# A change to a kernel

A Trainium2 kernel in raw Bass. Each change is traced through the code before it is run; then its result is given, and at the end why.

## The inputs

From the reference program:

~~~python
D_MODEL = 1024
BATCH = 1
SEQ = 512
DEPTH = 1
DEC_BATCH = 8
DEC_SEQ = 4
PAST_LEN = 2048
PAGE_SIZE = 128
ATT_HEADS = 8
ATT_KV_HEADS = 2
ATT_HEAD_DIM = 64
ATT_GROUP = ATT_HEADS // ATT_KV_HEADS
WINDOW = 128
ROPE_THETA = 10000.0
DN_HEADS = 4
DN_HEAD_DIM = 128
CONV_WIDTH = 4
DN_CHUNK = 64
MEM_LEN = 256
X_HEADS = 4
X_HEAD_DIM = D_MODEL // X_HEADS
N_KEYS = 128
N_EXPERTS = N_KEYS * N_KEYS
PEER_HEADS = 8
PEER_QDIM = 256
PEER_TOPK = 16
PEER_BLOCK = 128
LN_EPS = 1e-5
RMS_EPS = 1e-6
NEG_INF = -1e30
DEEPNORM_ALPHA = (2 * DEPTH) ** 0.25
DEEPNORM_BETA = (8 * DEPTH) ** -0.25
ATT_Q = ATT_HEADS * ATT_HEAD_DIM
ATT_KV = ATT_KV_HEADS * ATT_HEAD_DIM
DN_W = DN_HEADS * DN_HEAD_DIM
MIX_WIDTH = ATT_Q + DN_W
CONV_CH = 3 * DN_W
IN_SIZES = (ATT_Q, ATT_KV, ATT_KV, CONV_CH, DN_HEADS, DN_HEADS, DN_W)
IN_SPLITS = tuple(int(s) for s in np.cumsum(IN_SIZES)[:-1])
kernel_name = 'hymba_swa_gdn_peer_step'
~~~

The reference program's inputs, by name, type and shape:

~~~text
x_prompt: float32 [1, 512, 1024]
x_sample: float32 [8, 4, 1024]
cache_swa_k: float32 [1, 8, 128, 2, 64]
cache_swa_v: float32 [1, 8, 128, 2, 64]
state_dn: float32 [1, 8, 4, 128, 128]
state_dn_conv: float32 [1, 8, 3, 1536]
cache_mem_k: float32 [1, 8, 256, 4, 256]
cache_mem_v: float32 [1, 8, 256, 4, 256]
mem_prompt: float32 [1, 256, 1024]
w_in: float32 [1, 1024, 2824]
w_conv: float32 [1, 4, 1536]
dn_a_log: float32 [1, 4]
dn_dt_bias: float32 [1, 4]
dn_norm_g: float32 [1, 128]
attn_sinks: float32 [1, 8]
w_o: float32 [1, 1024, 1024]
ln1_g: float32 [1, 1024]
ln1_b: float32 [1, 1024]
w_cq: float32 [1, 1024, 1024]
w_ck: float32 [1, 1024, 1024]
w_cv: float32 [1, 1024, 1024]
w_co: float32 [1, 1024, 1024]
ln2_g: float32 [1, 1024]
ln2_b: float32 [1, 1024]
w_pq: float32 [1, 1024, 8, 256]
peer_keys1: float32 [1, 128, 128]
peer_keys2: float32 [1, 128, 128]
peer_u: float32 [1, 16384, 1024]
peer_v: float32 [1, 16384, 1024]
ln3_g: float32 [1, 1024]
ln3_b: float32 [1, 1024]
~~~

## The kernel

This version passes the check below. Parts that the changes do not touch are left out, as marked.

~~~python
from contextlib import ExitStack
import concourse.bass as bass
from concourse import mybir
F32 = mybir.dt.float32
F32R = mybir.dt.float32r
U32 = mybir.dt.uint32
ALU = mybir.AluOpType
ACT = mybir.ActivationFunctionType
AX = mybir.AxisListType.X
P = 128
D = 1024
KD = D // P
SEQ = 512
NB, NL = 8, 4
SAMP = NB * NL
TOK = SEQ + SAMP
HALF = TOK // 2
NT = 5
ROWS = [P, P, P, P, SAMP]
ALPHA = 2.0 ** 0.25
# ... lines 21 to 23 left out
XH = 4
NK = 128
PH, TOPK = 8, 16
LN_EPS, RMS_EPS = 1e-5, 1e-6
# ... lines 28 to 38 left out
K_ID = _cols(P)
K_SWA = _cols(2 * P)
K_SMP = _cols(P + SAMP)
K_UT = _cols(P)
K_ONE = _cols(P)
K_UTS = _cols(SAMP)
K_ONES = _cols(SAMP)
# ... lines 46 to 48 left out
K_IOTA = _cols(NK)
K_COS = _cols(NT * 32)
K_SIN = _cols(NT * 32)
K_HEAD = _cols(P)
K_SEL = _cols(SAMP)
# ... lines 54 to 56 left out
A_X = A_CST + K_N
A_XT = A_X + NT * D
A_FREE = A_XT + KD * TOK
# ... lines 60 to 104 left out
def words(c, at, *shape, rows=P):
    n = 1
    for s in shape:
        n *= s
    start = max(x for x in c.tensors if x <= at)
    v = c.tensors[start][0:rows, at - start:at - start + n]
    return shaped(v, *shape)
def shaped(v, *shape):
    if len(shape) == 1:
        return v
    names = "abcd"[:len(shape)]
    return v.rearrange(f"p ({' '.join(names)}) -> p {' '.join(names)}", **dict(zip(names, shape)))
def cst(c, at, n, rows=P):
    return c.tensors[0][0:rows, A_CST + at:A_CST + at + n]
def over(ap, axis, shape):
    return ap.unsqueeze(axis).broadcast_to(shape)
def bank(c, i, n=512, rows=P):
    return c.ps[0:rows, 512 * i:512 * i + n]
def tile_cols(n):
    return slice(P * n, P * n + ROWS[n])
HI, LO = 0, 1
QUADS = P // SAMP
def plain(ap):
    return ap.bitcast(F32)
def rounded(c, name, at, *shape):
    n = 1
    for s in shape:
        n *= s
    base = c.nc.lookup_mloc(c.tensors[0]).addr
    return shaped(c.nc.alloc_sbuf_tensor_at(name, [P, n], F32R, offset=base + 4 * at, align_bytes=16)[:, :], *shape)
# ... lines 135 to 139 left out
        ins = pe.matmul(out, w[LO], m[HI], start=False, stop=stop and k == last)
    return ins
def turn_x(pe, c, n, h, o):
    xa, ident, r = words(c, A_X, NT, D), cst(c, K_ID, P), ROWS[n]
    for j in range(4):
        k = 4 * h + j
        ins = pe.transpose(bank(c, o)[:, r * j:r * j + r], xa[0:r, n, P * k:P * k + P], ident[0:r, 0:r])
# ... lines 147 to 155 left out
A_PXL = A_HC + CCH * PADW
A_RING = A_PXL + KD * TOK
W_RING = 3
PIECE = 2 * P
SLOT = KD * (PIECE + 8)
assert A_RING + 2 * W_RING * SLOT <= ARENA
PIECES = [(C_CONV + PIECE * i, PIECE) for i in range(6)] + [(C_Q, PIECE), (C_Q + PIECE, PIECE), (C_K, PIECE)]
PIECES += [(C_B, PIECE + 8), (C_Z + PIECE, PIECE)]
CONV_PIECES, KV_PIECE = 6, 8
A_MIX = A_CT + NT * CONV
# ... lines 166 to 191 left out
    xa = words(c, A_X, NT, D)
    xh, xl = rounded(c, "projected_x_high", A_XT, KD, TOK), rounded(c, "projected_x_low", A_PXL, KD, TOK)
# ... lines 194 to 199 left out
    raw = [words(c, A_RING + SLOT * i, SLOT) for i in range(W_RING)]
    low = [rounded(c, f"w_in_low{i}", A_RING + SLOT * i, SLOT) for i in range(W_RING)]
# ... lines 202 to 205 left out
    ident = cst(c, K_ID, P)
    plan = projection_plan()
    last = {item[1]: g for g, item in enumerate(plan)}
    first = {item[1]: g for g, item in reversed(list(enumerate(plan)))}
# ... lines 210 to 215 left out
    w_hi, w_lo, x_lo = c.sem("w_in_high_set"), c.sem("w_in_low_set"), c.sem("proj_x_low_set")
# ... lines 217 to 446 left out
    ident = cst(c, K_ID, P)
# ... lines 448 to 468 left out
    stored = c.sem("window_stored")
# ... lines 470 to 835 left out
def phase_delta(c):
# ... lines 837 to 848 left out
    at = [A_SM3]
# ... lines 850 to 858 left out
    ms, eps = small(NT, 4), small(1)
    def unit(base, n, rows=P):
# ... lines 861 to 869 left out
    ident = cst(c, K_ID, P)
# ... lines 871 to 884 left out
    stored = s("delta_stored")
# ... lines 886 to 890 left out
    with nc.Block(no_gpsimd_drain=True) as block:
# ... lines 892 to 1079 left out
        def _(v):
            step = c.dve_step.on(v)
            def rows(n, a, k, scale, out, heads=4):
# ... lines 1083 to 1213 left out
        def _(pool):
            def rows(n, a, scale, k, src=None):
# ... lines 1216 to 1238 left out
class LayerNorm:
    def __init__(self, c, name, gain_bias, at):
        self.c, self.xa, self.gb = c, words(c, A_X, NT, D), gain_bias
        self.stats, self.mean_var = words(c, at, NT, 12), words(c, at + NT * 12, NT, 2)
        self.gb_in, self.var_set, self.std_set, self.normed = (c.sem(name + x) for x in ("_gain_in", "_var_set", "_std_set", "_tile_done"))
# ... lines 1244 to 1247 left out
    def statistics(self, v, step, n):
        r = ROWS[n]
        st, mv = self.stats[0:r, n].rearrange("p (h s) -> p h s", h=2), self.mean_var[0:r, n]
        for h in range(2):
            ins = v.bn_stats(st[:, h], self.xa[0:r, n, 512 * h:512 * h + 512])
        step(ins)
        step(v.bn_aggr(mv, self.stats[0:r, n]))
        v.tensor_scalar(mv[:, 1:2], mv[:, 1:2], LN_EPS, None, ALU.add).then_inc(self.var_set, 1)
    def root(self, act, n):
# ... lines 1257 to 1274 left out
M_XL = M_G + 2 * D
# ... lines 1276 to 1287 left out
X_CO_LOW = [(0, M_WOH + 4 * D, 4), (4, M_XL, 4)]
# ... lines 1289 to 1297 left out
SPLIT = 2 * P
# ... lines 1299 to 1303 left out
def phase_cross(c):
    nc, d = c.nc, c.dram
    xa, xt, mix = words(c, A_X, NT, D), words(c, A_XT, KD, TOK), words(c, A_MIX, NT, D)
    sample_mix = words(c, A_MIX + 4 * D, 4, SAMP)
    xh, xl = rounded(c, "x_high", A_XT, KD, TOK), rounded(c, "x_low", M_XL, KD, TOK)
# ... lines 1309 to 1315 left out
    for k0, at, n in X_CO_LOW:
        raw, low = words(c, at, n, D), rounded(c, f"w_co_low{k0}", at, n, D)
        for k in range(n):
            w_co[k0 + k], w_col[k0 + k] = raw[:, k], low[:, k]
    for k0, at, n in X_CO_HIGH:
# ... lines 1321 to 1328 left out
    ident = cst(c, K_ID, P)
# ... lines 1330 to 1332 left out
    scale = (D // XH) ** -0.5
    rows = "(k p) c -> p k c"
    halves = (slice(0, SPLIT), slice(SPLIT, TOK))
# ... lines 1336 to 1339 left out
    mix_turned, x_hi, x_lo = s("mix_turned"), s("x_high_set"), s("x_low_set")
    out, resid, mk_turned, mk_out = s("mix_out_done"), s("mix_residual_set"), s("mem_k_turned"), s("mem_k_turned_out")
# ... lines 1342 to 1347 left out
    k_in, v_in = [s(f"mem_k_in{i}") for i in range(2)], [s(f"mem_v_in{b}") for b in range(NB)]
# ... lines 1349 to 1363 left out
    with nc.Block(no_gpsimd_drain=True) as block:
        @block.sync
        def _(sp):
# ... lines 1367 to 1377 left out
            def load_co(i):
                k0, at, n = X_CO_LOW[i]
# ... lines 1380 to 1410 left out
        def _(pe):
# ... lines 1412 to 1453 left out
            def query(i):
                ch, half = i % KD, i // KD
                cols = halves[half]
# ... lines 1457 to 1462 left out
                part = slice(P * (ch % 2), P * (ch % 2) + P)
# ... lines 1464 to 1584 left out
        def _(act):
# ... lines 1586 to 1620 left out
            for i in range(2 * KD):
                cols = halves[i // KD]
# ... lines 1623 to 1626 left out
            def exps(n, b0):
# ... lines 1628 to 1631 left out
                for h in range(XH):
                    ins = act.activation(pr[0:r, n % 2, h], bank(c, b0 + h // 2, 512, r)[:, MEM * (h % 2):MEM * (h % 2) + MEM], ACT.Exp,
                                         bias=mx[0:r, n, h:h + 1], scale=scale, accum_out=sums[0:r, n, h:h + 1])
# ... lines 1635 to 1694 left out
        def _(v):
            step = c.dve_step.on(v)
            def low_turned(no, h, n, o):
                r = ROWS[n]
                v.wait_ge(x_hi, no + 1)
                cols = tile_cols(n)
# ... lines 1701 to 1709 left out
            def residual(n):
                r = ROWS[n]
                for h in range(2):
                    v.wait_ge(out, 2 * n + h + 1)
                    x = xa[0:r, n, 512 * h:512 * h + 512]
                    v.scalar_tensor_tensor(x, x, ALPHA, bank(c, out_bank(n, h), 512, r), ALU.mult, ALU.add).then_inc(resid, 1)
                v.wait_ge(resid, 2 * n + 2)
                ln.statistics(v, step, n)
# ... lines 1718 to 1782 left out
            ps = pts.rearrange("p h m t -> p (h m) t")
# ... lines 1784 to 1802 left out
            v.tensor_tensor(ol[:, :, SEQ:TOK], bank(c, 4, KD * SAMP).rearrange("p (c t) -> p c t", c=KD), plain(xh[:, :, SEQ:TOK]),
                            ALU.subtract).then_inc(o_lo, 1)
# ... lines 1805 to 1810 left out
F_SC = A_FREE
F_SC_END = F_SC + NT * 16 * NK
# ... lines 1813 to 1818 left out
def phase_scores(c):
# ... lines 1820 to 1824 left out
    ident = cst(c, K_ID, P)
# ... lines 1826 to 1828 left out
    x_hi, x_lo, w_hi, w_lo = s("x2_high_set"), s("x2_low_set"), s("w_pq_high_set"), s("w_pq_low_set")
    q_done, q_out, scored, score_out = s("peer_q_done"), s("peer_q_out"), s("peer_scored"), s("peer_scores_out")
    PAIRS = 3
    with nc.Block(no_gpsimd_drain=True) as block:
# ... lines 1833 to 1842 left out
        def _(pe):
# ... lines 1844 to 1847 left out
            pe.wait_ge(x_lo, KD)
            def queries(h):
                pe.wait_ge(w_lo, h + 1)
                for i in range(4):
# ... lines 1852 to 1855 left out
                    cols = slice(HALF * half, HALF * half + HALF)
# ... lines 1857 to 1877 left out
        def _(act):
            for k in range(KD):
                act.copy(xr[:, HI, k], xt[:, k]).then_inc(x_hi, 1)
            act.wait_ge(keys_turned, 1)
            act.copy(keyt[:], bank(c, 7, 2 * NK).rearrange("p (i k) -> p i k", i=2)).then_inc(keys_out, 1)
            def split(h):
# ... lines 1884 to 1886 left out
                act.copy(wr[:, h % 2, HI], w[:, h % 4]).then_inc(w_hi, 1)
# ... lines 1888 to 1903 left out
        def _(v):
            for k in range(KD):
                v.wait_ge(x_hi, k + 1)
                v.tensor_tensor(xr[:, LO, k], xt[:, k], plain(xr[:, HI, k]), ALU.subtract).then_inc(x_lo, 1)
            def split(h):
                v.wait_ge(w_hi, h + 1)
                v.tensor_tensor(wr[:, h % 2, LO], w[:, h % 4], plain(wr[:, h % 2, HI]), ALU.subtract).then_inc(w_lo, 1)
# ... lines 1911 to 1922 left out
TG = 32
GT = 3
DN = SEQ - P
OCT = 8
BF16 = mybir.dt.bfloat16
DENSE = DN // P
NTG = DN // TG
UG = 2
# ... lines 1931 to 1937 stand in the diff
ROWSETS = PAIRS_EACH + PAIRS
WIDE = 10 * 8
H_U = F_SC_END
H_R = H_U + 2 * UG * D
H_E = H_R + 2 * D
H_T = H_E
H_V = H_E + PH * 256
# ... lines 1945 to 1947 left out
H_HOT = H_X + D
H_END = H_HOT + D
H_G = A_XT
H_C = H_G + 2 * UG * DN
H_RX = H_C + PH * WIDE
P_IDS = A_FREE - 2 * ROWSETS
# ... lines 1954 to 1959 stand in the diff
RING = len(SLOTS)
def after(eng, sem, n):
    if not isinstance(n, int) or n > 0:
        eng.wait_ge(sem, n)
UNROLL = 2
def span(eng, first, stop, body):
    assert (stop - first) % UNROLL == 0
    with eng.Fori(first, stop - UNROLL + 1, UNROLL) as i:
        body(i, first % 2)
        for more in range(1, UNROLL):
            body(i + more, (first + more) % 2)
def looped(eng, first, stop, last, body):
    for i in range(first):
        body(i, i % 2)
    span(eng, first, stop, body)
    for i in range(stop, last):
# ... lines 1976 to 1984 stand in the diff
    xa, sc = words(c, A_X, NT, D), words(c, F_SC, NT, 16, NK)
    u, hid = words(c, H_U, 2, UG, D), words(c, H_G, 2, UG, DN)
    utr = shaped(c.utr[:, :], 2, 2, KD, P)
    best, where, keys16 = words(c, H_V, 16, 16), words(c, H_V + 256, 256).bitcast(U32), words(c, H_V + 512, 128).bitcast(BF16)
# ... lines 1989 to 1996 left out
    firm = plain(c.hot[:, :])
    hot2, gated = [firm[:, 0:OCT * P], firm[:, 2 * OCT * P:3 * OCT * P]], [firm[:, OCT * P:2 * OCT * P], words(c, H_HOT, OCT * P)]
    gst = [words(c, a, NK, TG) for a in F_GST]
    ident, iota, one_head = cst(c, K_ID, P), cst(c, K_IOTA, NK), cst(c, K_HEAD, P)
    xs, ring = words(c, H_X, D), [words(c, a, D) for a in SLOTS]
    small = plain(c.gate_hi[:, :])
# ... lines 2003 to 2009 stand in the diff
    hot_set, hot_first, made, gkept = s("gated_one_hots_set"), s("first_one_hots_set"), s("gates_made"), s("gates_kept")
    xs_in, ids_set, exp_s, gelu_s = s("sample_x_in"), s("expert_ids_set"), s("gathered_gate_exps"), s("gathered_gelu")
    row_in, row_used, gated_s = [s(f"expert_row_in{i}") for i in range(RING)], s("expert_row_used"), s("gathered_gates_set")
    u_rows = d.peer_u[0].rearrange("(b a) d -> a b d", a=P)
    def token_groups(eng, group, tokens):
# ... lines 2015 to 2021 stand in the diff
        @block.sync
        def _(sp):
            def load(q, slot):
                after(sp, turned, q * UG - UG)
                sp.dma_start(u[:, slot], u_rows[:, bass.ds(q * UG, UG)]).then_inc(u_in[slot], 16)
            def group(q, slot, b):
                if b == 0:
                    if not isinstance(q, int) or q + 1 < NQ:
                        load(q + 1, 1 - slot)
                else:
                    if not isinstance(q, int) or q > 0:
                        store(q - 1, 1 - slot)
            def store(q, slot):
                sp.wait_ge(gelu_done, q * UG + UG)
                sp.dma_start(c.hidden_dram[:, bass.ds(q * UG, UG), 0:DN], hid[:, slot]).then_inc(hid_stored[slot], 16)
            def store_gates(tg, slot):
                sp.wait_ge(gkept, tg * QG + QG)
                sp.dma_start(c.gates_dram[:, bass.ds(tg, 1)].rearrange("p g k t -> p (g k) t"), gst[slot]).then_inc(gates_stored[slot], 16)
            def tokens(tg, slot, j):
                if j == 1 and (not isinstance(tg, int) or tg > 0):
                    store_gates(tg - 1, 1 - slot)
# ... lines 2043 to 2055 stand in the diff
                after(pe, ut_low, n - 1)
                for k in range(KD):
                    ins = pe.transpose(bank(c, 4 * b, D)[:, P * k:P * k + P], u[:, slot, b, P * k:P * k + P], ident)
                ins.then_inc(turned, 1)
# ... lines 2060 to 2072 left out
            def nothing():
                pass
            def group(q, slot, b, between=nothing, afterwards=nothing):
                n = q * UG + b
                if b == 0:
                    turn(n + 1, slot, 1)
                elif not isinstance(q, int) or q + 1 < NQ:
                    pe.wait_ge(u_in[1 - slot], loads(q + 1, 1 - slot))
                    turn(n + 1, 1 - slot, 0)
                hidden(n, b, between, afterwards)
            def tokens(tg, i):
                g = tg * QG + i
                slot, first = i // 2 % 2, i % 2 * 4
                if first == 0:
                    pe.wait_ge(hot_set, tg * (QG // 2) + (i // 2 + 1))
                after(pe, gkept, g - 1)
                for t in range(4):
                    cols = slice(P * (first + t), P * (first + t) + P)
                    ins = pe.matmul(bank(c, 6 + i % 2)[:, P * t:P * t + P], hot2[slot][:, cols], gated[slot][:, cols], start=True, stop=True)
                ins.then_inc(made, 1)
            def sums_of_gates():
                pe.wait_ge(exps, 1)
# ... lines 2095 to 2101 stand in the diff
                    pe.wait_ge(pairs_out, n - 1)
# ... lines 2103 to 2116 stand in the diff
                after(act, hid_done, n - 1)
                act.wait_ge(turned, n + 1)
                act.copy(utr[:, b, HI], bank(c, 4 * b, D).rearrange("p (k a) -> p k a", k=KD)).then_inc(ut_kept, 1)
            def group(q, slot, b):
                n = q * UG + b
                if b == 0 or not isinstance(q, int) or q + 1 < NQ:
                    keep(n + 1, 1 - b)
                if b == 0:
                    after(act, hid_stored[slot], loads(q, slot) - 16)
                act.wait_ge(hid_done, n + 1)
                act.activation(hid[:, slot, b], bank(c, 2 + b, DN), ACT.Gelu_apprx_tanh).then_inc(gelu_done, 1)
            def both(q, slot):
                for b in range(UG):
                    group(q, slot, b)
            def tokens(tg, slot, j):
                if j == 0:
                    after(act, gates_stored[slot], loads(tg, slot) - 16)
                for i in range(EACH * j, EACH * j + EACH):
# ... lines 2135 to 2155 stand in the diff
        def _(pool):
            pool.wait_ge(ids_set, 1)
            for no in range(ROWSETS):
                i = no % RING
# ... lines 2160 to 2162 left out
                pool.indirect_dma_start(out=ring[i], out_offset=None, in_=d.peer_u[0],
                                        in_offset=bass.IndirectOffsetOnAxis(ap=ids[:, no:no + 1], axis=0)).then_inc(row_in[i], 16)
        @block.vector
        def _(v):
            step = c.dve_step.on(v)
            lows, dots, spent = [0], [0], [0.0, 0.0]
            def low():
                n = lows[0]
                v.wait_ge(ut_kept, n + 1)
                v.tensor_tensor(utr[:, n % 2, LO], bank(c, 4 * (n % 2), D).rearrange("p (k a) -> p k a", k=KD), plain(utr[:, n % 2, HI]),
                                ALU.subtract).then_inc(ut_low, 1)
                lows[0] += 1
            def dot():
                no = dots[0]
                v.wait_ge(row_in[no % RING], 16 * (no // RING + 1))
                v.scalar_tensor_tensor(ring[no % RING], ring[no % RING], 1.0, xs if no < PAIRS_EACH else xa[:, GT], ALU.mult, ALU.mult,
                                       accum_out=hid_s[:, no:no + 1]).then_inc(row_used, 1)
                dots[0] += 1
# ... lines 2181 to 2260 left out
            pick(4, DOTS_BY[4]).then_inc(picked, 1)
# ... lines 2262 to 2267 left out
            v.wait_ge(xs_in, 16 * QUADS)
            pick(GT, DOTS_BY[GT]).then_inc(picked, 1)
# ... lines 2270 to 2272 left out
            for n in range(3):
                pick(n, DOTS_BY[n]).then_inc(picked, 1)
                v.wait_ge(picked, n + 3)
                if n == 1:
# ... lines 2277 to 2279 left out
                    step(divided(GT, 1))
            while lows[0] < UG * BEFORE:
                low()
            v.wait_ge(sums, 1)
            step(v.reciprocal(inv, bank(c, 6, DN)))
# ... lines 2285 to 2291 stand in the diff
                keys, k2 = over(iota, 1, [P, OCT, NK]), hot2[slot].rearrange("p (t k) -> p t k", t=OCT)
                k1 = gated[slot].rearrange("p (t k) -> p t k", t=OCT)
                v.tensor_tensor(k1, keys, over(kt[:, 0, t0:t0 + OCT], 2, [P, OCT, NK]), ALU.is_equal).then_inc(hot_first, 1)
                v.tensor_tensor(k2, keys, over(kt[:, 1, t0:t0 + OCT], 2, [P, OCT, NK]), ALU.is_equal)
                v.wait_ge(hot_first, o + 1)
                v.tensor_tensor(k1, k1, over(kt[:, 3, t0:t0 + OCT], 2, [P, OCT, NK]), ALU.mult).then_inc(hot_set, 1)
                if lows[0] < NK:
# ... lines 2299 to 2304 stand in the diff
                r = slice(SAMP * i, SAMP * i + SAMP)
                v.tensor_tensor(hid_s[r, 0:PAIRS_EACH], hid_s[r, 0:PAIRS_EACH], gates_of[4][r, PAIRS_EACH * i:PAIRS_EACH * i + PAIRS_EACH], ALU.mult).then_inc(gated_s, 1)
            v.wait_ge(gated_s, 1 + QUADS)
GB = 4
# ... lines 2309 to 2444 stand in the diff
            added = [0]
            def values(upto):
                for no in range(added[0], min(upto, ROWSETS)):
                    row, into, g = ring[no % V_RING], acc if no < PAIRS_EACH else acc_g, gate_q[:, no:no + 1]
                    v.wait_ge(row_in[no % V_RING], 16 * (no // V_RING + 1))
                    after(v, row_used, no)
                    if no in (0, PAIRS_EACH):
                        ins = v.tensor_scalar(into, row, g, None, ALU.mult)
                    else:
# ... lines 2454 to 2537 stand in the diff
        "mem_prompt", "w_in", "w_conv", "dn_a_log", "dn_dt_bias", "dn_norm_g", "attn_sinks", "w_o", "ln1_g", "ln1_b",
        "w_cq", "w_ck", "w_cv", "w_co", "ln2_g", "ln2_b", "w_pq", "peer_keys1", "peer_keys2", "peer_u", "peer_v",
        "ln3_g", "ln3_b"]
_OUTS = [("y_prompt", (1, SEQ, D)), ("y_sample", (NB, NL, D)), ("swa_k_prompt", (1, 1, P, 2, HD)),
# ... lines 2542 to 2545 left out
def run_phases(c, phases):
    nc = c.nc
    for phase in phases:
        own = []
        c.sem = lambda name: own.append(nc.alloc_semaphore(name)) or own[-1]
# ... lines 2551 to 2553 left out
def hymba_step(nc, dram):
    with ExitStack() as ctx:
        c = Program(nc, dram)
        c.shared_sem = lambda name: ctx.enter_context(nc.semaphore(name))
        c.ps = ctx.enter_context(nc.psum_tensor("ps", [P, 8 * 512], F32))
        c.dve_step = Steps(c.shared_sem("dve_step"))
        c.act_step = Steps(c.shared_sem("act_step"))
        c.gates_dram = nc.dram_tensor("gates", (P, NTG, NK, TG), F32)[:, :, :, :]
        c.hidden_dram = nc.dram_tensor("hidden", (P, NK, TOK), F32)[:, :, :]
# ... lines 2563 to 2566 left out
        def high_low(scope, name, n):
            return scope.enter_context(nc.sbuf_tensor(name, [P, n], F32R))
# ... lines 2569 to 2604 left out
    for name, shape in _OUTS:
# ... lines 2606 to 2609 left out
~~~

## The check

Each version is built for the chip and then run in the instruction-level simulator with its race detector on. The run must end, and the outputs must be finite and agree with the reference within bounds. A version can fail by a data race, a semaphore race, a deadlock, NaN or inf, wrong values, a read of memory that it has not written, or a refusal by the build. The simulator fills memory that was never written with NaN and refuses most reads of bytes that still belong to an earlier tile. The race detector takes semaphore waits and drains, with what follows from them, as order. Queue order serves between TensorE's matmuls and transposes, except in the row-tile case below; on another engine it does not order a compute instruction's write after an earlier compute instruction's read, whatever the distance. It also counts as data races, when nothing orders them, two engines on one PSUM bank and 32-partition quadrant, reads included; two matmuls from different row tiles of one tiling mode into one bank and quadrant; and two Pool instructions in which different Q7 cores both read or both write the same 16 partitions, the cores being counted from each operand's start partition. A wait on an engine's compute instruction covers its earlier compute instructions. Most reads of SBUF or PSUM bytes last written under another tensor's name are refused, padding included.

## Change 1, to the kernel above

~~~diff
--- before.py
+++ after.py
@@ -1931,7 +1931,7 @@
 NQ = NK // UG
 QG = TG // 4
 QT = 2
-BEFORE = NQ - QT * NTG
+BEFORE = NQ - QT * NTG - 1
 EACH = QG // (QT * UG)
 PAIRS = PH * TOPK
 PAIRS_EACH = PAIRS // QUADS
@@ -1954,6 +1954,10 @@
 P_HID = P_IDS + ROWSETS
 assert H_RX + D <= P_IDS
 F_GST = (F_SC, F_SC + NK * TG)
+SEARCHED = A_FREE + 2 * KD * TOK + NT * 16 * NK + 4 * D + 6 * 4 * P + TOK
+OUTPUTS = A_FREE + 4 * 4 * D + 4 * 4 * TOK
+V_FIRST = A_FREE + 2 * KD * TOK
+GATES_FIRST = SEARCHED + H_V - F_SC_END
 F_LAST = F_SC + 4 * 16 * NK
 assert 2 * NK * TG <= F_LAST - F_SC and 2 * DN <= H_K - H_V and 4 * DN <= PH * 256
 SLOTS = (F_LAST, F_LAST + D, H_R, H_R + D, H_RX)
@@ -1976,9 +1980,9 @@
         body(i, i % 2)
 def loads(i, slot):
     return 16 * (i // 2 + 1) if isinstance(i, int) else (i - slot) * 8 + 16
-GATES_AT = 24
+GATES_AT = 25
 DOT_EVERY, LOW_EVERY = 2.2, 4.7
-DOTS_BY = {4: 0, GT: 18, 0: 36, 1: 52, 2: 68}
+DOTS_BY = {4: 0, GT: 16, 0: 32, 1: 46, 2: 59}
 def phase_hidden(c):
     nc, d = c.nc, c.dram
     xr = shaped(c.xr[:, :], 2, KD, TOK)
@@ -2003,7 +2007,12 @@
     eid, head_sum, gates_of = small[:, 0:PAIRS], small[:, PAIRS:PAIRS + PH], {4: small[:, 256:384], GT: small[:, 384:512]}
     ids, hid_s = words(c, P_IDS, ROWSETS).bitcast(U32), words(c, P_HID, ROWSETS)
     s = c.sem
-    u_in, hid_stored, gates_stored = ([s(f"{x}{i}") for i in range(2)] for x in ("expert_u_in", "hidden_stored", "gates_stored"))
+    u_in, gates_stored = ([s(f"{x}{i}") for i in range(2)] for x in ("expert_u_in", "gates_stored"))
+    hid_stored = c.hid_stored = [c.shared_sem(f"hidden_stored{i}") for i in range(2)]
+    c.first_v, c.first_gated = c.shared_sem("first_expert_v_in"), c.shared_sem("first_gates_in")
+    v_rows = d.peer_v[0].rearrange("(b a) d -> a b d", a=P)
+    v_first, gates_first, hid_first = c.handed = [plain(rounded(c, name, at, *shape)) for name, at, shape in (
+        ("first_v", V_FIRST, (4, D)), ("first_gates", GATES_FIRST, (NTG, 4, TG)), ("first_hidden", GATES_FIRST + 4 * DN, (4, DN)))]
     turned, ut_kept, ut_low, hid_done, gelu_done = (s("expert_" + x) for x in ("u_turned", "u_kept", "u_low_set", "hidden_done", "gelu_done"))
     picked, pairs_turned, pairs_out, exps, sums, gates_set = (s("peer_" + x) for x in (
         "tile_picked", "pairs_turned", "pairs_turned_out", "gate_exps", "gate_sums", "gates_set"))
@@ -2015,7 +2024,7 @@
         def body(tg, slot):
             for i in range(QT):
                 for b in range(UG):
-                    group(tg * QT + (BEFORE + i), i, b)
+                    group(tg * QT + (BEFORE + i), (BEFORE + i) % 2, b)
                     tokens(tg, slot, i * UG + b)
         looped(eng, 2, NTG - 2, NTG, body)
     with nc.Block(no_gpsimd_drain=True) as block:
@@ -2043,13 +2052,24 @@
             load(0, 0)
             for i in range(QUADS):
                 sp.dma_start(xs[SAMP * i:SAMP * i + SAMP], xa[0:SAMP, 4]).then_inc(xs_in, 16)
-            looped(sp, 2, BEFORE, BEFORE, lambda q, slot: [group(q, slot, b) for b in range(UG)])
+            looped(sp, 3, BEFORE, BEFORE, lambda q, slot: [group(q, slot, b) for b in range(UG)])
             token_groups(sp, group, tokens)
-            store(NQ - 1, (NQ - 1) % 2)
+            group(NQ - 1, 1, 0)
+            group(NQ - 1, 1, 1)
+            sp.wait_ge(gates_stored[0], 16 * (NTG // 2))
+            for e in range(2):
+                sp.dma_start(v_first[:, 2 * e:2 * e + 2], v_rows[:, 2 * e:2 * e + 2]).then_inc(c.first_v, 16)
             store_gates(NTG - 1, (NTG - 1) % 2)
             for i in range(2):
-                sp.wait_ge(hid_stored[i], 16 * (NQ // 2))
-                sp.wait_ge(gates_stored[i], 16 * (NTG // 2))
+                sp.wait_ge(hid_stored[i], 16)
+            sp.wait_ge(gates_set, 1)
+            sp.dma_start(hid_first, c.hidden_dram[:, 0:4, 0:DN]).then_inc(c.first_gated, 16)
+            sp.wait_ge(gates_stored[1], 16 * (NTG // 2 - 1))
+            sp.dma_start(gates_first[:, 0:NTG - 1].rearrange("p g b t -> p g (b t)"),
+                         c.gates_dram[:, 0:NTG - 1, 0:4].rearrange("p g b t -> p g (b t)")).then_inc(c.first_gated, 16)
+            sp.dma_start(gates_first[:, NTG - 1], gst[1][:, 0:4]).then_inc(c.first_gated, 16)
+            store(NQ - 1, 1)
+            sp.wait_ge(gates_stored[1], 16 * (NTG // 2))
         @block.tensor
         def _(pe):
             def turn(n, slot, b):
@@ -2095,7 +2115,7 @@
                 pe.matmul(bank(c, 6, DN), one_head, gate, start=True, stop=True).then_inc(sums, 1)
             pe.wait_ge(u_in[0], 16)
             turn(0, 0, 0)
-            looped(pe, 2, BEFORE - 2, BEFORE - 1, lambda q, slot: [group(q, slot, b) for b in range(UG)])
+            looped(pe, 3, BEFORE - 2, BEFORE - 1, lambda q, slot: [group(q, slot, b) for b in range(UG)])
             pe.wait_ge(picked, NT)
             for n in range(DENSE):
                 if n >= 2:
@@ -2103,14 +2123,16 @@
                 for i in range(3):
                     ins = pe.transpose(bank(c, 6 + n % 2)[:, P * i:P * i + P], kept[:, n, i], ident)
                 ins.then_inc(pairs_turned, 1)
-            group(BEFORE - 1, 1, 0, nothing, sums_of_gates)
-            group(BEFORE - 1, 1, 1)
+            group(BEFORE - 1, 0, 0, nothing, sums_of_gates)
+            group(BEFORE - 1, 0, 1)
             def body(tg, slot):
                 for i in range(QT):
                     for b in range(UG):
                         at = (i * UG + b) * EACH
-                        group(tg * QT + (BEFORE + i), i, b, lambda: tokens(tg, at), lambda: tokens(tg, at + 1))
+                        group(tg * QT + (BEFORE + i), (BEFORE + i) % 2, b, lambda: tokens(tg, at), lambda: tokens(tg, at + 1))
             looped(pe, 2, NTG - 2, NTG, body)
+            group(NQ - 1, 1, 0)
+            group(NQ - 1, 1, 1)
         @block.scalar
         def _(act):
             def keep(n, b):
@@ -2135,21 +2157,22 @@
                     act.wait_ge(made, tg * QG + (i + 1))
                     act.copy(gst[slot][:, :, 4 * i:4 * i + 4].rearrange("p k t -> p t k"), bank(c, 6 + i % 2).rearrange("p (t k) -> p t k", t=4)).then_inc(gkept, 1)
             keep(0, 0)
-            for q in range(2):
+            for q in range(3):
                 both(q, q % 2)
-            span(act, 2, GATES_AT, both)
+            span(act, 3, GATES_AT, both)
             for i, n in enumerate((4, GT)):
                 act.wait_ge(ids_set, i + 1)
                 act.activation(gates_of[n], kept[:, n, 2], ACT.Exp).then_inc(exp_s, 1)
             span(act, GATES_AT, BEFORE - 2, both)
-            both(BEFORE - 2, 0)
+            both(BEFORE - 2, 1)
             for n in range(DENSE):
                 act.wait_ge(pairs_turned, n + 1)
                 act.copy(kt[:, 0:3, P * n:P * n + P], bank(c, 6 + n % 2, 3 * P).rearrange("p (i t) -> p i t", i=3)).then_inc(pairs_out, 1)
             act.wait_ge(pairs_out, DENSE)
             act.activation(gate, kt[:, 2], ACT.Exp).then_inc(exps, 1)
-            both(BEFORE - 1, 1)
+            both(BEFORE - 1, 0)
             token_groups(act, group, tokens)
+            both(NQ - 1, 1)
             act.wait_ge(row_used, ROWSETS)
             act.activation(hid_s, hid_s, ACT.Gelu_apprx_tanh).then_inc(gelu_s, 1)
         @block.gpsimd
@@ -2285,7 +2308,7 @@
             v.tensor_tensor(kt[:, 3], gate, inv, ALU.mult).then_inc(gates_set, 1)
             v.wait_ge(gates_set, 1)
             low()
-            before, octets = dots[0], NTG * QG // 2 - 3
+            before, octets = dots[0], NTG * QG // 2 + 3
             for o in range(NTG * QG // 2):
                 t0, slot = OCT * o, o % 2
                 after(v, made, 2 * (o - 1))
@@ -2299,6 +2322,10 @@
                     low()
                 while dots[0] < min(ROWSETS, before - (before - ROWSETS) * (o + 1) // octets):
                     dot()
+            while lows[0] < NK:
+                low()
+            while dots[0] < ROWSETS:
+                dot()
             v.wait_ge(gelu_s, 1)
             v.tensor_tensor(hid_s[:, PAIRS_EACH:], hid_s[:, PAIRS_EACH:], gates_of[GT], ALU.mult).then_inc(gated_s, 1)
             for i in range(QUADS):
@@ -2309,136 +2336,170 @@
 NG = NK // GB
 V_RING = 4
 O_V = A_FREE
-O_G = O_V + 2 * 2 * D
-O_H = O_G + 2 * GB * DN
-O_GH = O_H + 2 * GB * DN
-O_R = O_GH + 2 * DN
-O_BIAS = O_R + (V_RING - 1) * D
-O_END = O_BIAS + D
+O_G1 = O_V + 2 * 2 * D
+O_H1 = O_G1 + GB * DN
+O_GH = O_H1 + GB * DN
+O_BIAS = O_GH + 2 * DN
+O_G0 = A_FREE + GATES_FIRST - OUTPUTS
+O_R = O_G0 + 2 * GB * DN
+O_END = O_R + (V_RING - 1) * D
+assert O_BIAS + D <= O_G0
 O_A = A_XT
 O_AG = O_A + D
 O_RX = O_AG + D
 O_ST = O_RX + D
-assert O_ST + NT * 16 <= P_IDS and K_SWA + D <= K_IOTA
-ROWS_BY = 112
+assert O_ST + NT * 16 + 1 <= P_IDS and K_SWA + D <= K_IOTA
+ROWS_BY = 116
+X_LOW = 4 * GB * DN
 def phase_combine(c):
     nc, d = c.nc, c.dram
     xa = words(c, A_X, NT, D)
-    vv, gt, ht, gated = words(c, O_V, 2, 2, D), words(c, O_G, 2, NTG, GB, TG), words(c, O_H, 2, GB, DN), words(c, O_GH, 2, DN)
-    vr, gr = shaped(c.vr[:, :], 2, 2, GB * D), shaped(c.gr[:, :], 2, 2, GB * TOK)
+    vv, gated = words(c, O_V, 2, 2, D), words(c, O_GH, 2, DN)
+    first, *handed = c.handed
+    gt, ht = [handed[0], words(c, O_G1, NTG, GB, TG)], [handed[1], words(c, O_H1, GB, DN)]
+    vr, gr = shaped(c.vr[:, :], 2, 2, GB * D), shaped(c.gr[:, 0:X_LOW], 2, 2, GB * DN)
+    xh, xl, one = (c.gr[:, a:a + n] for a, n in ((X_LOW, D), (X_LOW + D, D), (X_LOW + 2 * D, P)))
     ring = [words(c, a, D) for a in (O_R, O_R + D, O_R + 2 * D, O_RX)]
-    acc, acc_g, turned_out, quads = words(c, O_A, D), words(c, O_AG, D), words(c, O_G, KD, DN), words(c, O_R, QUADS - 1, D, rows=SAMP)
+    acc, acc_g = words(c, O_A, D), words(c, O_AG, D)
     ids, gate_q = words(c, P_IDS, ROWSETS).bitcast(U32), words(c, P_HID, ROWSETS)
     gain, bias = cst(c, K_SWA, D), words(c, O_BIAS, D)
-    stats, mean, root, shift = words(c, O_ST, NT, 12), words(c, O_ST + NT * 12, NT, 2), words(c, O_ST + NT * 14, NT), words(c, O_ST + NT * 15, NT)
+    stats, mean, root, eps = words(c, O_ST, NT, 12), words(c, O_ST + NT * 12, NT, 2), words(c, O_ST + NT * 14, NT), words(c, O_ST + NT * 15, 1)
     ident = cst(c, K_ID, P)
     s = c.sem
     v_in, g_in, h_in = ([s(f"{x}_in{i}") for i in range(2)] for x in ("expert_v", "gates", "hidden"))
-    first_v, first_gated = ([s(f"first_{x}_in{b}") for b in range(GB)] for x in ("expert_v", "gates"))
-    v_hi, v_lo, gated_set, g_hi, g_lo, out_done = (s("expert_" + x) for x in (
-        "v_high_set", "v_low_set", "gated", "gated_high_set", "gated_low_set", "out_done"))
+    v_hi, v_lo, gated_set, g_hi, g_lo, out_done, tile_out = (s("expert_" + x) for x in (
+        "v_high_set", "v_low_set", "gated", "gated_high_set", "gated_low_set", "out_done", "tile_out"))
+    x_hi, x_lo, x_added, one_set, eps_set = (s(x) for x in ("x3_high_set", "x3_low_set", "x3_added", "identity_rounded", "eps_set"))
     row_in, row_used = [s(f"value_row_in{i}") for i in range(V_RING)], s("value_row_used")
-    chunk_done, out_act, out_dve, out_back = s("out_chunk_done"), s("outputs_kept_act"), s("outputs_kept_dve"), s("outputs_turned_back")
-    norm_in, quads_moved = s("last_gain_and_bias_in"), s("sample_quads_moved")
-    resid, var_set, std_set, shift_set, normed, gained, y_set = (s("last_" + x) for x in (
-        "residual_set", "variance_set", "deviation_set", "shift_set", "normalised", "gained", "tile_done"))
-    stored = s("y_stored")
+    norm_in, quads_added = s("last_gain_and_bias_in"), s("sample_quads_added")
+    var_set, std_set, y_set, stored = (s("last_" + x) for x in ("variance_set", "deviation_set", "half_tile_set", "y_stored"))
     v_rows = d.peer_v[0].rearrange("(b a) d -> a b d", a=P)
-    STATIC, TAIL = 4, 2
+    STATIC, TAIL = 4, 4
     ORDER = [GT, 4, 0, 1, 2]
     place = {n: i for i, n in enumerate(ORDER)}
-    def load_gates(sp, g, count, at, slot, sem_g, sem_h):
-        sp.dma_start(gt[:, slot, :, at:at + count].rearrange("p g b t -> p g (b t)"),
-                     c.gates_dram[:, :, bass.ds(g * GB + at, count)].rearrange("p g b t -> p g (b t)")).then_inc(sem_g, 16)
-        sp.dma_start(ht[:, slot, at:at + count], c.hidden_dram[:, bass.ds(g * GB + at, count), 0:DN]).then_inc(sem_h, 16)
+    X_AT = {2: 0, 5: 1, 8: 2}
+    SUM_AT = ROWS_BY + 1
+    assert GB * (NG - TAIL) <= ROWS_BY and X_LOW + 2 * D + P <= 4 * GB * TOK
     with nc.Block(no_gpsimd_drain=True) as block:
         @block.sync
         def _(sp):
-            for b in range(GB):
-                sp.dma_start(vv[:, b // 2, b % 2], v_rows[:, b]).then_inc(first_v[b], 16)
-                load_gates(sp, 0, 1, b, 0, first_gated[b], first_gated[b])
             def body(g, slot):
                 if isinstance(g, int) and g == 0:
                     return
+                if isinstance(g, int) and g == 1:
+                    for e in range(2):
+                        sp.dma_start(vv[:, e], v_rows[:, GB + 2 * e:GB + 2 * e + 2]).then_inc(v_in[e], 16)
+                    for i in range(2):
+                        sp.wait_ge(c.hid_stored[i], 16 * (NQ // 2))
                 after(sp, gated_set, (g - 1) * GB)
-                load_gates(sp, g, GB, 0, slot, g_in[slot], h_in[slot])
+                sp.dma_start(gt[slot].rearrange("p g b t -> p g (b t)"),
+                             c.gates_dram[:, :, bass.ds(g * GB, GB)].rearrange("p g b t -> p g (b t)")).then_inc(g_in[slot], 16)
+                sp.dma_start(ht[slot], c.hidden_dram[:, bass.ds(g * GB, GB), 0:DN]).then_inc(h_in[slot], 16)
+                if isinstance(g, int) and g == 1:
+                    return
                 for e in range(2):
                     sp.wait_ge(v_lo, (g - 1) * GB + (2 * e + 2))
                     sp.dma_start(vv[:, e], v_rows[:, bass.ds(g * GB + 2 * e, 2)]).then_inc(v_in[e], 16)
+                if isinstance(g, int) and g == 2:
+                    sp.dma_start(gain, d.ln3_g[0].partition_broadcast(P)).then_inc(norm_in, 16)
+                    sp.dma_start(bias, d.ln3_b[0].partition_broadcast(P)).then_inc(norm_in, 16)
             looped(sp, STATIC, NG - TAIL, NG, body)
-            sp.dma_start(gain, d.ln3_g[0].partition_broadcast(P)).then_inc(norm_in, 16)
-            sp.dma_start(bias, d.ln3_b[0].partition_broadcast(P)).then_inc(norm_in, 16)
             for i, n in enumerate(ORDER):
-                sp.wait_ge(y_set, i + 1)
                 dst = d.y_prompt[0, P * n:P * n + P] if n < 4 else d.y_sample.rearrange("b l d -> (b l) d")
-                sp.dma_start(dst, xa[0:ROWS[n], n]).then_inc(stored, 16)
-            sp.wait_ge(stored, 16 * NT)
+                for h in range(2):
+                    cols = slice(512 * h, 512 * h + 512)
+                    sp.wait_ge(y_set, 2 * i + h + 1)
+                    sp.dma_start(dst[:, cols], xa[0:ROWS[n], n, cols]).then_inc(stored, 16)
+            sp.wait_ge(stored, 16 * 2 * NT)
         @block.tensor
         def _(pe):
+            def product(slot, b, x, y, t, start=False, stop=False):
+                for h in range(2):
+                    ins = pe.matmul(bank(c, 2 * t + h), gr[:, slot, x, DN * b + P * t:DN * b + P * t + P], vr[:, slot, y, D * b + 512 * h:D * b + 512 * h + 512],
+                                    start=start, stop=stop)
+                return ins
             def body(g, slot):
+                if isinstance(g, int) and g == NG - 1:
+                    return
                 for b in range(GB):
                     n = g * GB + b
-                    end = isinstance(n, int) and n == NK - 1
+                    pe.wait_ge(v_hi, n + 1)
+                    pe.wait_ge(g_hi, n + 1)
+                    for t in range(DENSE):
+                        product(slot, b, HI, HI, t, start=isinstance(n, int) and n == 0)
                     pe.wait_ge(v_lo, n + 1)
+                    for t in range(DENSE):
+                        product(slot, b, HI, LO, t)
                     pe.wait_ge(g_lo, n + 1)
-                    for k in range(KD):
-                        for x, y in ((HI, HI), (HI, LO), (LO, HI)):
-                            ins = pe.matmul(bank(c, k, DN), vr[:, slot, x, D * b + P * k:D * b + P * k + P], gr[:, slot, y, TOK * b:TOK * b + DN],
-                                            start=isinstance(n, int) and n == 0 and x == y, stop=end and x == LO)
-                        if end:
-                            ins.then_inc(chunk_done, 1)
-                    if not end:
-                        ins.then_inc(out_done, 1)
+                    for t in range(DENSE):
+                        ins = product(slot, b, LO, HI, t)
+                    ins.then_inc(out_done, 1)
+                    if isinstance(n, int) and n in X_AT:
+                        t = X_AT[n]
+                        pe.wait_ge(one_set, 1)
+                        pe.wait_ge(x_lo, t + 1)
+                        for x in (xh, xl):
+                            for h in range(2):
+                                ins = pe.matmul(bank(c, 2 * t + h), one, x[:, 512 * h:512 * h + 512], start=False, stop=False)
+                        ins.then_inc(x_added, 1)
+                    if isinstance(n, int) and n == SUM_AT:
+                        pe.wait_ge(row_used, ROWSETS)
+                        for h in range(2):
+                            ins = pe.matmul(bank(c, 6 + h, rows=SAMP), cst(c, K_SEL, SAMP), acc[:, 512 * h:512 * h + 512], start=True, stop=True)
+                        ins.then_inc(quads_added, 1)
             looped(pe, STATIC, NG - TAIL, NG, body)
-            pe.wait_ge(out_act, KD // 2)
-            pe.wait_ge(out_dve, KD // 2)
-            for n in range(DENSE):
-                for k in range(KD):
-                    ins = pe.transpose(bank(c, 2 * n + k // 4)[:, P * (k % 4):P * (k % 4) + P], turned_out[:, k, P * n:P * n + P], ident)
-                ins.then_inc(out_back, 1)
-            pe.wait_ge(out_back, DENSE)
+            for t in range(DENSE):
+                for b in range(GB):
+                    n, slot = (NG - 1) * GB + b, (NG - 1) % 2
+                    if t == 0:
+                        pe.wait_ge(v_lo, n + 1)
+                        pe.wait_ge(g_lo, n + 1)
+                    product(slot, b, HI, HI, t)
+                    product(slot, b, HI, LO, t)
+                    ins = product(slot, b, LO, HI, t, stop=b == GB - 1)
+                ins.then_inc(tile_out, 1)
+            pe.wait_ge(tile_out, DENSE)
         @block.scalar
         def _(act):
             def deviation(n):
+                r = ROWS[n]
                 act.wait_ge(var_set, place[n] + 1)
-                act.activation(root[0:ROWS[n], n:n + 1], mean[0:ROWS[n], n, 1:2], ACT.Sqrt).then_inc(std_set, 1)
-            def normalise(n):
-                r = ROWS[n]
-                act.wait_ge(shift_set, place[n] + 1)
-                act.activation(xa[0:r, n], xa[0:r, n], ACT.Identity, bias=shift[0:r, n:n + 1], scale=root[0:r, n:n + 1]).then_inc(normed, 1)
-            jobs = {120: lambda: deviation(GT), 122: lambda: normalise(GT), 123: lambda: deviation(4), 125: lambda: normalise(4)}
+                act.activation(root[0:r, n:n + 1], mean[0:r, n, 1:2], ACT.Sqrt, bias=eps[0:r]).then_inc(std_set, 1)
+            jobs = {ROWS_BY + 2: lambda: deviation(GT), ROWS_BY + 5: lambda: deviation(4)}
             def body(g, slot):
                 for b in range(GB):
                     n = g * GB + b
                     after(act, out_done, n - 7)
                     if isinstance(g, int) and g == 0:
-                        act.wait_ge(first_v[b], 16)
+                        act.wait_ge(c.first_v, 32)
                     elif b % 2 == 0:
                         act.wait_ge(v_in[b // 2], g * 16)
-                    act.copy(vr[:, slot, HI, D * b:D * b + D], vv[:, b // 2, b % 2]).then_inc(v_hi, 1)
+                    if isinstance(n, int) and n == GB:
+                        act.wait_ge(v_lo, GB)
+                    raw = first[:, b] if isinstance(g, int) and g == 0 else vv[:, b // 2, b % 2]
+                    act.copy(vr[:, slot, HI, D * b:D * b + D], raw).then_inc(v_hi, 1)
                     act.wait_ge(gated_set, n + 1)
-                    act.copy(gr[:, slot, HI, TOK * b:TOK * b + DN], gated[:, b % 2]).then_inc(g_hi, 1)
+                    act.copy(gr[:, slot, HI, DN * b:DN * b + DN], gated[:, b % 2]).then_inc(g_hi, 1)
+                    if isinstance(n, int) and n in X_AT:
+                        t = X_AT[n]
+                        if t == 0:
+                            act.copy(one, ident).then_inc(one_set, 1)
+                        else:
+                            act.wait_ge(x_added, t)
+                        act.activation(xh, xa[:, t], ACT.Identity, scale=ALPHA).then_inc(x_hi, 1)
                     if isinstance(n, int) and n in jobs:
                         jobs[n]()
+            act.wait_ge(eps_set, 1)
             looped(act, STATIC, NG - TAIL, NG, body)
-            for k in range(0, KD, 2):
-                act.wait_ge(chunk_done, k + 1)
-                act.copy(turned_out[:, k], bank(c, k, DN)).then_inc(out_act, 1)
-            for n in range(DENSE):
-                deviation(n)
-                normalise(n)
+            for t in range(DENSE):
+                deviation(t)
         @block.gpsimd
         def _(pool):
+            pool.wait_ge(c.hid_stored[1], 16 * (NQ // 2))
             for no in range(ROWSETS):
                 after(pool, row_used, no - V_RING + 1)
                 pool.indirect_dma_start(out=ring[no % V_RING], out_offset=None, in_=d.peer_v[0],
                                         in_offset=bass.IndirectOffsetOnAxis(ap=ids[:, no:no + 1], axis=0)).then_inc(row_in[no % V_RING], 16)
-            pool.wait_ge(row_used, ROWSETS)
-            for i in range(1, QUADS):
-                pool.dma_start(quads[:, i - 1], acc[SAMP * i:SAMP * i + SAMP]).then_inc(quads_moved, 16)
-            for n in range(2):
-                pool.wait_ge(gained, place[n] + 1)
-                pool.tensor_tensor(xa[:, n], xa[:, n], bias, ALU.add).then_inc(y_set, 1)
         @block.vector
         def _(v):
             step = c.dve_step.on(v)
@@ -2454,84 +2515,76 @@
                         ins = v.scalar_tensor_tensor(into, row, g, into, ALU.mult, ALU.add)
                     ins.then_inc(row_used, 1)
                 added[0] = max(added[0], min(upto, ROWSETS))
-            def statistics(n):
+            def statistics(n, halves):
                 r = ROWS[n]
                 for h in range(2):
-                    ins = v.bn_stats(stats[0:r, n].rearrange("p (h s) -> p h s", h=2)[:, h], xa[0:r, n, 512 * h:512 * h + 512])
+                    ins = v.bn_stats(stats[0:r, n].rearrange("p (h s) -> p h s", h=2)[:, h], halves[h])
                 step(ins)
-                step(v.bn_aggr(mean[0:r, n], stats[0:r, n]))
-                v.tensor_scalar(mean[0:r, n, 1:2], mean[0:r, n, 1:2], LN_EPS, None, ALU.add).then_inc(var_set, 1)
-            def shifted(n):
+                v.bn_aggr(mean[0:r, n], stats[0:r, n]).then_inc(var_set, 1)
+            def centred(n, x):
+                r = ROWS[n]
+                v.wait_ge(norm_in, 32)
+                v.wait_ge(var_set, place[n] + 1)
+                step(v.scalar_tensor_tensor(xa[0:r, n], x, mean[0:r, n, 0:1], gain[0:r], ALU.subtract, ALU.mult))
+            def finished(n):
                 r = ROWS[n]
                 v.wait_ge(std_set, place[n] + 1)
                 step(v.reciprocal(root[0:r, n:n + 1], root[0:r, n:n + 1]))
-                v.scalar_tensor_tensor(shift[0:r, n:n + 1], mean[0:r, n, 0:1], -1.0, root[0:r, n:n + 1], ALU.mult, ALU.mult).then_inc(shift_set, 1)
-            def gained_(n):
-                r = ROWS[n]
-                v.wait_ge(normed, place[n] + 1)
-                v.tensor_tensor(xa[0:r, n], xa[0:r, n], gain[0:r], ALU.mult).then_inc(gained, 1)
-            def biased(n):
-                r = ROWS[n]
-                v.wait_ge(gained, place[n] + 1)
-                v.tensor_tensor(xa[0:r, n], xa[0:r, n], bias[0:r], ALU.add).then_inc(y_set, 1)
+                for h in range(2):
+                    x = xa[0:r, n, 512 * h:512 * h + 512]
+                    v.scalar_tensor_tensor(x, x, root[0:r, n:n + 1], bias[0:r, 512 * h:512 * h + 512], ALU.mult, ALU.add).then_inc(y_set, 1)
+            def halves_of(x):
+                return [x[:, 512 * h:512 * h + 512] for h in range(2)]
             def tile3():
                 v.wait_ge(row_used, ROWSETS)
                 step(v.scalar_tensor_tensor(xa[:, GT], xa[:, GT], ALPHA, acc_g, ALU.mult, ALU.add))
-                statistics(GT)
+                statistics(GT, halves_of(xa[:, GT]))
             def samples():
                 x = xa[0:SAMP, 4]
-                v.wait_ge(quads_moved, 16 * (QUADS - 1))
-                step(v.scalar_tensor_tensor(x, x, ALPHA, acc[0:SAMP], ALU.mult, ALU.add))
-                for i in range(QUADS - 1):
-                    step(v.tensor_tensor(x, x, quads[:, i], ALU.add))
-            def ready(n):
-                v.wait_ge(norm_in, 32)
-                gained_(n)
-                biased(n)
-            jobs = {ROWS_BY + 2: tile3, ROWS_BY + 4: samples, ROWS_BY + 6: lambda: statistics(4),
-                    121: lambda: shifted(GT), 124: lambda: shifted(4), 125: lambda: ready(GT), 127: lambda: ready(4)}
+                v.wait_ge(quads_added, 1)
+                for h, part in enumerate(halves_of(x)):
+                    ins = v.scalar_tensor_tensor(part, part, ALPHA, bank(c, 6 + h, rows=SAMP), ALU.mult, ALU.add)
+                step(ins)
+                statistics(4, halves_of(x))
+            def rest(n):
+                centred(n, xa[0:ROWS[n], n])
+                finished(n)
+            jobs = {ROWS_BY + 1: tile3, ROWS_BY + 3: lambda: rest(GT), ROWS_BY + 4: samples, ROWS_BY + 6: lambda: rest(4)}
+            v.memset(eps, LN_EPS).then_inc(eps_set, 1)
             for n in range(NK):
                 g, b = n // GB, n % GB
                 slot = g % 2
-                v.wait_ge(v_hi, n + 1)
-                v.tensor_tensor(vr[:, slot, LO, D * b:D * b + D], vv[:, b // 2, b % 2], plain(vr[:, slot, HI, D * b:D * b + D]),
-                                ALU.subtract).then_inc(v_lo, 1)
                 if g == 0:
-                    v.wait_ge(first_gated[b], 32)
+                    v.wait_ge(c.first_gated, 48)
                 elif b == 0:
                     v.wait_ge(g_in[slot], 16 * (g // 2 + slot))
                     v.wait_ge(h_in[slot], 16 * (g // 2 + slot))
                 after(v, g_lo, n - 1)
-                v.tensor_tensor(gated[:, b % 2].rearrange("p (g t) -> p g t", t=TG), ht[:, slot, b].rearrange("p (g t) -> p g t", t=TG),
-                                gt[:, slot, :, b], ALU.mult).then_inc(gated_set, 1)
+                v.tensor_tensor(gated[:, b % 2].rearrange("p (g t) -> p g t", t=TG), ht[slot][:, b].rearrange("p (g t) -> p g t", t=TG),
+                                gt[slot][:, :, b], ALU.mult).then_inc(gated_set, 1)
+                v.wait_ge(v_hi, n + 1)
+                if n == GB:
+                    v.wait_ge(v_lo, GB)
+                raw = first[:, b] if g == 0 else vv[:, b // 2, b % 2]
+                v.tensor_tensor(vr[:, slot, LO, D * b:D * b + D], raw, plain(vr[:, slot, HI, D * b:D * b + D]), ALU.subtract).then_inc(v_lo, 1)
+                if n == 2:
+                    v.wait_ge(c.hid_stored[1], 16 * (NQ // 2))
                 values(-(-(n - 1) * ROWSETS // (ROWS_BY - 1)))
                 v.wait_ge(g_hi, n + 1)
-                v.tensor_tensor(gr[:, slot, LO, TOK * b:TOK * b + DN], gated[:, b % 2], plain(gr[:, slot, HI, TOK * b:TOK * b + DN]),
+                v.tensor_tensor(gr[:, slot, LO, DN * b:DN * b + DN], gated[:, b % 2], plain(gr[:, slot, HI, DN * b:DN * b + DN]),
                                 ALU.subtract).then_inc(g_lo, 1)
+                if n in X_AT:
+                    t = X_AT[n]
+                    v.wait_ge(x_hi, t + 1)
+                    v.scalar_tensor_tensor(xl, xa[:, t], ALPHA, plain(xh), ALU.mult, ALU.subtract).then_inc(x_lo, 1)
                 if n in jobs:
                     jobs[n]()
-            v.wait_ge(g_lo, NK)
-            for k in range(1, KD, 2):
-                v.wait_ge(chunk_done, k + 1)
-                v.tensor_copy(turned_out[:, k], bank(c, k, DN)).then_inc(out_dve, 1)
-            def residual(n):
-                v.wait_ge(out_back, n + 1)
-                for h in range(2):
-                    x = xa[:, n, 512 * h:512 * h + 512]
-                    ins = v.scalar_tensor_tensor(x, x, ALPHA, bank(c, 2 * n + h), ALU.mult, ALU.add)
-                step(ins)
-                statistics(n)
-            residual(0)
-            residual(1)
-            shifted(0)
-            residual(2)
-            gained_(0)
-            shifted(1)
-            gained_(1)
-            shifted(2)
-            gained_(2)
-            v.wait_ge(y_set, place[2])
-            biased(2)
+            for t in range(DENSE):
+                v.wait_ge(tile_out, t + 1)
+                statistics(t, [bank(c, 2 * t + h) for h in range(2)])
+                centred(t, c.ps[:, 1024 * t:1024 * t + 1024])
+                finished(t)
+            v.wait_ge(y_set, 2 * NT)
 def phase_finish(c):
     pass
 _INS = ["x_prompt", "x_sample", "cache_swa_k", "cache_swa_v", "state_dn", "state_dn_conv", "cache_mem_k", "cache_mem_v",
~~~

### Trace

1. The diff, hunk by hunk.
- Constants: `BEFORE` = 64 - 24 - 1 = 39; new addresses `V_FIRST` and `GATES_FIRST`.
- `GATES_AT` becomes 25 and `DOTS_BY` is smaller.
- `phase_hidden` setup: `hid_stored`, `first_v` and `first_gated` become shared semaphores; three tensors are handed on.
- SP: odd spans, a last group 63, prefetch DMAs, fewer closing waits.
- PE and ACT: slot parity shifts, group 63 comes after the token groups.
- Vector: tail loops for lows and dots.
- `phase_combine`: output is token-major in banks 0 to 5, samples in banks 6 and 7; `gr` also holds `xh`, `xl`, `one`; the layer norm is regrouped; `acc` stays at `A_XT`.

2. Loop bounds. SP `looped(sp, 3, BEFORE, BEFORE` runs 36 dynamic bodies, PE 3 to 37 runs 34, ACT 3 to 25 and 25 to 37 run 22 and 12; all are even. Token groups use q = 2tg + 39 + i, from 39 to 62, with slots 1 and 0, so `group(63, 1, ...)` completes 64. Lows: 78 + 1 + 48 = 127, and `while lows[0] < NK` gives the 128th. PE's `hidden(127)` therefore gets its low. Closed.

3. Can an added wait lock the pick stage? ACT now runs q up to 24 before `ids_set`, and PE runs q up to 37 before `picked`, so 51 lows are available before `ids_set` and 77 before `picked`. How many lows `pick` issues is left out, so nothing is decided here.

4. Where do the handed tensors lie? Taking the added sums as the physical layout: `V_FIRST` is A_FREE+8704, the `F_SC` tensor, and its 4096 words are exactly `gst[0]`. SP waits `gates_stored[0]` at 96, which is tg 0, 2, ..., 10, before loading `v_first`. `GATES_FIRST` is the physical `H_V`; the loads there follow `gates_set`, which follows the last use of `gate` and `inv`, and the `kept` transposes through `pairs_out`. The exact end of `kept` is left out.

5. Partial counts. Does `hid_stored[i]` at 16 mean stores 0 and 1? ACT waits the earlier store before rewriting its slot, so store q+2 cannot be in flight with store q on one semaphore. The same holds for `gates_stored[1]` at 80, since ACT's tg=11 writes wait for 80. Each count has one meaning. `first_v` at 32 and `first_gated` at 48 are full totals.

6. Lifetime of the handed data in `phase_combine`. `v_first` covers words 8704 to 12800 of `vr`, that is slot 1. Group 0 writes only slot 0. At n=4 both ACT and Vector run `wait_ge(v_lo, GB)`, and `v_lo`=4 also follows `v_hi`=4, so all reads of `first` are over. The `gst[1]` slice read by the last gate prefetch lies in slot 1 LO and is also behind `first_gated` 48. `gt[0]` is reloaded at g=2 after `gated_set` 4, under the same name. Closed.

7. Which DMAs now survive the end of `phase_hidden`? The old closing lines waited `hid_stored[i]` at 512 for both slots; now both waits are 16. Of the `hid` stores, without a wait for the full count of their own semaphore there: store(62, slot 0), issued in `group(NQ - 1, 1, 1)`, and store(63, slot 1). ACT's last wait on slot 0 is for q=62: `loads(62, 0) - 16` = 496, which does not cover store(62). Both read `hid`, at `H_G = A_XT`: slot 0 is A_XT to +768, slot 1 is +768 to +1536.

8. Who writes those bytes next? `acc` is `O_A = A_XT`, 1024 words: all of `hid` slot 0 and 256 words of slot 1. Vector's `values` bound is -1 at n=0, 0 at n=1, 2 at n=2. So at n=2 `v.tensor_scalar(into, row, g, ...)` writes `acc`. The line before is `v.wait_ge(c.hid_stored[1], 16 * (NQ // 2))`, which covers store(63).

9. Does anything else put store(62) before that write? Pool waits only `hid_stored[1]`. SP waits both semaphores in combine at g=1, but Vector first meets a result of that at n=4 through `g_in[1]`. `first_gated` 48 and `v_hi` come from other DMAs and from ACT. No wait at 512 on `hid_stored[0]` reaches Vector by n=2. The semaphore increment, by the Trainium skill's DMA page, is ordered after earlier writes of each SDMA engine, and both stores span 128 partitions, so on silicon store(63)'s full count likely follows store(62). But the same page says completion is not FIFO per issuing engine, and the detector's stated orders are semaphore waits and drains. The omitted lines of `run_phases` might hold a drain; a drain of an engine does not by itself stand for the completion of SP's store(62). This stays open as an unordered read and write of the same SBUF words.

10. Combine's matmul chain. Each of banks 0 to 5 gets one `start` at n=0, HI×HI; the identity products at n=2, 5, 8 add with `start=False`. `xh` is rewritten only after `x_added`, which follows `x_lo`. `gr` needs 6144 + 2048 + 128 = 8320 of 8704 words. `act` waits `out_done` n-7 before reusing n-8's slot; the largest is 120 of 124. Closed.

11. Tail. Row sums end at n=116 (160); `tile3` at 117, ACT deviation at 118, `rest(GT)` at 119; `SUM_AT` 117 waits `row_used` 160; samples at 120, ACT at 121, `rest(4)` at 122. All these are in static groups. PE writes banks 2t and 2t+1 for the next tile while Vector reads the previous tile's, after `tile_out`. `scalar_tensor_tensor` has one PSUM tensor input. `eps` is set by `memset` and waited through `eps_set`. (x - mean)·gain·rstd + bias matches a layer norm, and y halves count to 10. No fault.

12. Space: combine's `O_END` grows from 15104 to 15904 words. `A_FREE` rests on omitted lines, so no total can be formed.

13. Weighing: loops, counts, matmul flags and the new norm hold together. The remaining fault is the removed wait on `hid_stored[0]`: store(62)'s read of `hid` slot 0 against Vector's first `acc` write at n=2. It does not depend on schedule for a detector that counts only waits, though DMA order on one queue could hide it. The forecast is a data race, with a pass close behind.

Verdict before the run: it fails with a data race (chance of passing: 45 in 100).

### Result

The version passed the check.

## Why change 1 passed

A near version read memory that it had not written, or went out of bounds:

~~~text
RuntimeError: Attempt to read data for sbuf tensor first_v_read_13268 (id: 58) accessed memory that's potentially conflicting with
  - scores (line 2617, 
~~~

From that version to this one:

~~~diff
--- before.py
+++ after.py
@@ -1958,4 +1958,5 @@
 OUTPUTS = A_FREE + 4 * 4 * D + 4 * 4 * TOK
 V_FIRST = A_FREE + 2 * KD * TOK
+GATES_FIRST = SEARCHED + H_V - F_SC_END
 F_LAST = F_SC + 4 * 16 * NK
 assert 2 * NK * TG <= F_LAST - F_SC and 2 * DN <= H_K - H_V and 4 * DN <= PH * 256
@@ -2011,5 +2012,6 @@
     c.first_v, c.first_gated = c.shared_sem("first_expert_v_in"), c.shared_sem("first_gates_in")
     v_rows = d.peer_v[0].rearrange("(b a) d -> a b d", a=P)
-    v_first, gates_first, hid_first = words(c, F_GST[0], 4, D), words(c, H_V, NTG, 4, TG), words(c, H_V + 4 * DN, 4, DN)
+    v_first, gates_first, hid_first = c.handed = [plain(rounded(c, name, at, *shape)) for name, at, shape in (
+        ("first_v", V_FIRST, (4, D)), ("first_gates", GATES_FIRST, (NTG, 4, TG)), ("first_hidden", GATES_FIRST + 4 * DN, (4, DN)))]
     turned, ut_kept, ut_low, hid_done, gelu_done = (s("expert_" + x) for x in ("u_turned", "u_kept", "u_low_set", "hidden_done", "gelu_done"))
     picked, pairs_turned, pairs_out, exps, sums, gates_set = (s("peer_" + x) for x in (
@@ -2339,7 +2341,6 @@
 O_GH = O_H1 + GB * DN
 O_BIAS = O_GH + 2 * DN
-O_G0 = A_FREE + H_V - F_SC_END + (SEARCHED - OUTPUTS)
-O_H0 = O_G0 + GB * DN
-O_R = O_H0 + GB * DN
+O_G0 = A_FREE + GATES_FIRST - OUTPUTS
+O_R = O_G0 + 2 * GB * DN
 O_END = O_R + (V_RING - 1) * D
 assert O_BIAS + D <= O_G0
@@ -2355,6 +2356,6 @@
     xa = words(c, A_X, NT, D)
     vv, gated = words(c, O_V, 2, 2, D), words(c, O_GH, 2, DN)
-    gt, ht = [words(c, a, NTG, GB, TG) for a in (O_G0, O_G1)], [words(c, a, GB, DN) for a in (O_H0, O_H1)]
-    first = plain(rounded(c, "first_v_read", V_FIRST, GB, D))
+    first, *handed = c.handed
+    gt, ht = [handed[0], words(c, O_G1, NTG, GB, TG)], [handed[1], words(c, O_H1, GB, DN)]
     vr, gr = shaped(c.vr[:, :], 2, 2, GB * D), shaped(c.gr[:, 0:X_LOW], 2, 2, GB * DN)
     xh, xl, one = (c.gr[:, a:a + n] for a, n in ((X_LOW, D), (X_LOW + D, D), (X_LOW + 2 * D, P)))
~~~

The riskiest place is the hand-over of prefetched data: `phase_hidden` loads expert rows, gates and hidden values that `phase_combine` reads, over bytes that other tensors used. The deciding rule is the check's own: most reads of bytes last written under another tensor's name are refused.

The passing version allocates each hand-over once with `rounded(c, name, at, *shape)`. It stores the views in `c.handed`, and combine takes them with `first, *handed = c.handed`, so writer and reader share a name.

The near version wrote the rows through `words(c, F_GST[0], 4, D)` and read them through `rounded(c, "first_v_read", V_FIRST, GB, D)`. The message names `first_v_read` against `scores`. Its gates and hidden values were likewise fetched by separate `words` views in the two phases; whether those would be refused too was not run.

The other risk is store(62) reading `hid` slot 0 before `acc` overwrites it. Vector first waits `first_gated` at 48, then `hid_stored[1]` at 512. Neither total is reached without SP DMAs issued after store(62): all three behind `first_gated`, and store(63), the last of the 32 stores behind `hid_stored[1]`. By the Trainium skill's DMA page a semaphore increment lands after every earlier write of its SDMA engine, and store(62) and store(63) each span 128 partitions, so 16 engines. That the detector credits this order is likely.

On a chip. No chip run of this version is shown, and a pass in the simulator leaves that open.

The trace in hindsight. Step 9 went wrong, and step 13 built the verdict on it. Step 9 noted that store(63)'s count follows store(62) on silicon, then set that aside with "completion is not FIFO per issuing engine". The skill page's example for that is a later DMA on one engine against an earlier one on sixteen; here both stores use all sixteen.

It also dismissed `first_gated` 48 as coming "from other DMAs". Those DMAs are issued by SP after `group(NQ - 1, 1, 1)`, which issues store(62), and Vector waits for them already at n=0. Asking for a wait on `hid_stored[0]` itself was therefore too strict.

Step 6 noted the shared name only for the gate reload. It did not test `first` for who wrote its bytes under which name, which is where the near version broke.

To carry over. When data is prefetched in one phase for the next, check that writer and reader use the same tensor allocation. Before calling an earlier DMA uncovered, check whether a later DMA from the same issuer, on the same set of SDMA engines, is waited for in full.
